# A change to a kernel

A Trainium2 kernel in raw Bass. Each change is traced through the code before it is run; then its result is given, and at the end why.

## The inputs

From the reference program:

~~~python
D_MODEL = 2048
BATCH = 1
SEQ = 256
DEPTH = 1
DEC_BATCH = 8
DEC_SEQ = 4
PAST_LEN = 1024
PAGE_SIZE = 128
HEAD_DIM = 128
A_GROUPS = ((128, 1), (512, 4), (2048, 16))
A_HPG = 2
A_HEADS = A_HPG * len(A_GROUPS)
A_QBLK = 128
B_HEADS = 4
B_BLOCK = 256
B_TOPK = 3
B_QBLK = 128
C_CHUNK = 128
C_GROUPS = 4
C_GROUP_DIM = 128
C_WIDTH = C_GROUPS * C_GROUP_DIM
D_WINDOWS = (2, 4, 8, 16)
D_GROUP_DIM = 128
D_WIDTH = len(D_WINDOWS) * D_GROUP_DIM
D_STATE = max(D_WINDOWS) - 1
D_FF = 5632
CONV_W = 3
REL_BUCKETS = 32
REL_MAX_EXACT = 16
REL_MAX_DIST = 2048
N_BIAS_HEADS = A_HEADS + B_HEADS
N_BRANCH = 4
EPS = 1e-6
NEG = -1e30
A_W = A_HEADS * HEAD_DIM
A_OUT = A_HPG * HEAD_DIM
B_W = B_HEADS * HEAD_DIM
OFF_AQ = 0
OFF_AK = OFF_AQ + A_W
OFF_AV = OFF_AK + A_W
OFF_BQ = OFF_AV + A_W
OFF_BK = OFF_BQ + B_W
OFF_BV = OFF_BK + B_W
OFF_C = OFF_BV + B_W
OFF_D = OFF_C + 2 * C_WIDTH
OFF_G = OFF_D + D_WIDTH
N_IN = OFF_G + N_BRANCH * D_MODEL
~~~

The reference program's inputs, by name, type and shape:

~~~text
x_prompt: float32 [1, 256, 2048]
x_sample: float32 [8, 4, 2048]
cache_win0: float32 [1, 8, 128, 2, 2, 128]
cache_win1: float32 [1, 8, 512, 2, 2, 128]
cache_win2: float32 [1, 8, 1024, 2, 2, 128]
cache_k: float32 [1, 80, 128, 4, 128]
cache_v: float32 [1, 80, 128, 4, 128]
page_table: int32 [8, 8]
state_pool: float32 [1, 8, 15, 512]
state_conv: float32 [1, 8, 2, 11264]
rel_bias_table: float32 [32, 10]
norm_mix_pre: float32 [1, 2048]
w_in: float32 [1, 2048, 13568]
c_ln_g: float32 [1, 512]
c_ws: float32 [1, 4, 128, 128]
c_bs: float32 [1, 4, 128]
d_w: float32 [1, 4, 128, 128]
d_scale: float32 [1, 512]
p_a: float32 [1, 256, 2048]
p_b: float32 [1, 512, 2048]
p_c: float32 [1, 512, 2048]
p_d: float32 [1, 512, 2048]
w_o: float32 [1, 2048, 2048]
norm_mix_post: float32 [1, 2048]
norm_ffn_pre: float32 [1, 2048]
w_up: float32 [1, 2048, 11264]
conv_w: float32 [1, 3, 11264]
conv_b: float32 [1, 11264]
w_down: float32 [1, 5632, 2048]
norm_ffn_post: float32 [1, 2048]
~~~

## The kernel

This version passes the check below. Parts that the changes do not touch are left out, as marked.

~~~python
from contextlib import ExitStack
import numpy as np
import concourse.bass as bass
from concourse import mybir
F32 = mybir.dt.float32
F32R = mybir.dt.float32r
I32 = mybir.dt.int32
ALU = mybir.AluOpType
ACT = mybir.ActivationFunctionType
AX = mybir.AxisListType
P = 128
D_MODEL, KC = 2048, 16
# ... lines 13 to 16 left out
A_HEADS, B_HEADS, HPG = 6, 4, 2
N_HEADS = A_HEADS + B_HEADS
# ... lines 19 to 35 left out
SEG = 4
UNIT_COLS = 512
N_RAW, N_SPLIT = 4, 2
N_UROW = 6
# ... lines 40 to 51 left out
        self.sem, self.known, self.key = sem, known, key
        self.n, self.round = 0, None
    def step(self, name, by=1):
        self.n += by
        self.known[self.key, name] = (self.n, self.round)
        return by
# ... lines 58 to 63 left out
    def at(self, name, i=None, back=0):
        n, loop = self.known.get((self.key, name), (1, None))
        if loop is None:
            return n
        per = self.known.get((self.key, "per", loop), 0)
        n -= back * per
        assert n >= 0, (self.key, name)
        return n if i is None else i * per + n
# ... lines 72 to 108 left out
def build(nc, known, d, o, ctx):
# ... lines 110 to 112 left out
    CH = TOK * 4
    R_XN = base
    R_Z = R_XN + 2 * KC * CH
    R_RAW = R_Z + 49152
    R_SPLIT = R_RAW + N_RAW * 8192
    R_M = R_SPLIT + 2 * N_SPLIT * 8192
    R_VTOK = R_M + N_O * CH
    R_U = R_VTOK + 2 * 1280 * 4 + 256
    R_SMALL = R_M + 2 * KC * CH
# ... lines 122 to 129 left out
        at = small[0]
        small[0] += (n + 31) // 32 * 32
        return sb(name, shape, dt, at)
    xn_hi = sb("xn_hi", [P, KC, TOK], F32R, R_XN)
    xn_lo = sb("xn_lo", [P, KC, TOK], F32R, R_XN + KC * CH)
    Z = sb("Z", [P, N_MIX, TOK], F32, R_Z)
    w_raw = [sb(f"w_raw{s}", [P, SEG, UNIT_COLS], F32, R_RAW + 8192 * s) for s in range(N_RAW)]
    w_hi = [sb(f"w_hi{s}", [P, SEG, UNIT_COLS], F32R, R_SPLIT + 8192 * s) for s in range(N_SPLIT)]
    w_lo = [sb(f"w_lo{s}", [P, SEG, UNIT_COLS], F32R, R_SPLIT + 8192 * (N_SPLIT + s)) for s in range(N_SPLIT)]
    x_nat = sb("x_nat", [P, 3, D_MODEL], F32, R_Z)
    xw = sb("xw", [P, KC, TOK], F32, R_Z + 3 * D_MODEL * 4)
    sq_n = sb("sq_n", [P, 2, 4, 512], F32, R_SPLIT + 8192 * N_SPLIT)
    sq_s = sb("sq_s", [NS, D_MODEL], F32, R_SPLIT + 8192)
    oh_prompt = sb("oh_prompt", [33, 4, 384], F32, R_Z + 3 * D_MODEL * 4 + KC * CH)
    x_T = sb("x_T", [P, KC, TOK], F32, R_M)
    prow = sb("prow", [88, 4, P], F32, R_M + KC * CH)
    nrow = sb("nrow", [72, P], F32, R_M + KC * CH + 2048)
    tabx = sb("tabx", [33, N_HEADS, P], F32, R_M + KC * CH + 2560)
    urow = sb("urow", [P, N_UROW, 384], F32, R_U)
    U = sb("U", [P, N_HEADS, 256], F32, R_U)
# ... lines 150 to 184 left out
    M_hi = sb("M_hi", [P, KC, TOK], F32R, R_M)
    M_lo = sb("M_lo", [P, KC, TOK], F32R, R_M + KC * CH)
    m_T = sb("m_T", [P, KC, TOK], F32, R_Z)
    x1 = sb("x1", [P, KC, TOK], F32, R_Z + KC * CH)
    hist_c = sb("hist_c", [P, 2 * FC, 16], F32, R_Z + 2 * KC * CH)
    crow = sb("crow", [P, 11, P], F32, R_Z + 2 * KC * CH + 2 * FC * 64)
# ... lines 191 to 203 left out
    gains = keep("gains", [P, 72])
# ... lines 205 to 207 left out
    tab = keep("tab", [33, N_HEADS])
    tab2 = keep("tab2", [65, N_HEADS])
# ... lines 210 to 234 left out
    NORM = {"mix_pre": 0, "mix_post": 16, "ffn_pre": 32, "ffn_post": 48, "c_ln": 64, "d_scale": 68}
    ps = nc.alloc_psum_tensor("ps", [P, 8, 512], F32)
    u_dram = nc.dram_tensor("u_dram", [N_HEADS, P, 384], F32)
    x_dram = nc.dram_tensor("x_dram", [P, KC, TOK], F32)
# ... lines 239 to 243 left out
    act = Count(sem("act_done"), known, "act")
    dve = Count(sem("dve_done"), known, "dve")
    pool = Count(sem("pool_done"), known, "pool")
    landed = {k: sem(f"landed_{k}") for k in
              ["prow", "nrow", "tab", "tab2", "oh_prompt", "x", "u", "x_saved", "hist", "ws", "dw", "small", "pages",
               "oh_sample", "x_back", "crow"]}
    x_landed = [sem(f"x_landed{q}") for q in range(4)]
    u_stored = [sem(f"u_stored{s}") for s in range(N_UROW)]
# ... lines 252 to 259 left out
    hi_ready, lo_ready, unit_done = sem("hi_ready"), sem("lo_ready"), sem("unit_done")
# ... lines 261 to 280 left out
    for h in range(B_HEADS):
        for m in range(2):
            units.append(([(Q_B + h, K_B + h, A_HEADS + h, A_HEADS + h)], 2 + h, m))
# ... lines 284 to 293 left out
    def unit_no(u0, per, i, j):
        if isinstance(i, int):
            return u0 + per * i + j, (u0 + per * i + j) // N_RAW, j % N_RAW, j % N_SPLIT
        return i * per + (u0 + j), i * (per // N_RAW) + (u0 + j) // N_RAW, j % N_RAW, j % N_SPLIT
    def ffn_unit(i, j):
        if isinstance(i, int) and i == 0:
            return unit_no(U_FFN, 12, 0, j)
        return unit_no(U_FFN - 4, 12, i, j)
    @block.sync
    def _(sp):
        sp.dma_start(x_nat[0:NS, 2, :], d["x_sample"].rearrange("n t c -> (n t) c")).then_inc(landed["x"], 16)
# ... lines 305 to 308 left out
        for name, dst, src in (
                ("nrow", nrow[0:16, :], d["norm_mix_pre"][0].rearrange("(c p) -> c p", p=P)),
                ("nrow", nrow[16:32, :], d["norm_mix_post"][0].rearrange("(c p) -> c p", p=P)),
                ("nrow", nrow[32:48, :], d["norm_ffn_pre"][0].rearrange("(c p) -> c p", p=P)),
                ("nrow", nrow[48:64, :], d["norm_ffn_post"][0].rearrange("(c p) -> c p", p=P)),
                ("nrow", nrow[64:68, :], d["c_ln_g"][0].rearrange("(c p) -> c p", p=P)),
                ("nrow", nrow[68:72, :], d["d_scale"][0].rearrange("(c p) -> c p", p=P)),
                ("tab", tab[0:32, :], d["rel_bias_table"])):
            sp.dma_start(dst, src).then_inc(landed[name], 16)
        def load(no, src):
            u, _, slot, _ = no
            if not isinstance(u, int) or u >= N_RAW:
                need = u - (N_RAW - 1)
                if not isinstance(need, int):
                    need = sp.snap(sp.to_reg(need))
                    sp.wait_ge(landed["x"], 16)
                sp.wait_ge(lo_ready, need)
            sp.dma_start(w_raw[slot][:, 0:src.shape[1], 0:src.shape[2]], src).then_inc(w_landed[slot], 16)
        def rows(w, r0, k, c0, n=UNIT_COLS):
            return w[bass.ds(r0, k * P), bass.ds(c0, n)].rearrange("(k p) c -> p k c", p=P)
        w_in, w_up, w_down = d["w_in"][0], d["w_up"][0], d["w_down"][0]
        def mix_group(i, h, g):
            for j in range(4):
                load(unit_no(4, 8, i, 4 * h + j), rows(w_in, j * 512, SEG, g * UNIT_COLS))
        for j in range(4):
            load(unit_no(0, 8, 0, j), rows(w_in, j * 512, SEG, 0))
        for name, dst, src in (
# ... lines 336 to 339 left out
                ("oh_prompt", oh_prompt[:, :, :], d["c_prompt"].rearrange("b (g i) -> b g i", g=4)),
# ... lines 341 to 346 left out
            sp.dma_start(dst, src).then_inc(landed[name], 16)
# ... lines 348 to 350 left out
        for s in range(N_UROW):
            sp.wait_ge(u_stored[s], 16 * len(range(s, N_HEADS, N_UROW)))
        sp.dma_start(U[:, :, :], bass.AP(u_dram.ap().tensor, P - 1, [[383, P], [P * 384, N_HEADS], [1, 256]]))\
            .then_inc(landed["u"], 16)
        for j in range(4):
            load(unit_no(36, 8, 0, j), rows(w_in, j * 512, SEG, 9 * UNIT_COLS))
        for j in range(4):
            load(unit_no(40, 8, 0, j), rows(w_in, j * 512, SEG, 10 * UNIT_COLS, 256))
# ... lines 359 to 361 left out
        for m in range(2):
            sp.wait_ge(act.sem, act.at(("k_tok", m)))
            sp.wait_ge(dve.sem, dve.at(("v_tok", m)))
            for g in range(3):
                if g == 0 and m == 0:
                    continue
# ... lines 368 to 393 left out
        for row, dst, n in ((0, 0, 32), (0, 32, 32), (32, 64, 1)):
            sp.dma_start(oh_sample[dst:dst + n, :], d["c_sample"][row:row + n, :]).then_inc(landed["oh_sample"], 16)
# ... lines 396 to 405 left out
        def value_loads(n, half):
            if half:
                sp.wait_ge(pe.sem, pe.at(("pv_b0", n)))
            elif n:
# ... lines 410 to 423 left out
        def gate_load(v):
            if v < N_GATE:
                i, b, j = v // 16, v // 4 % 4, v % 4
                load(unit_no(U_MIX, 16, 0, v), rows(w_in, j * 512, SEG, i * UNIT_COLS + (OFF_G + b * D_MODEL)))
            elif v < N_GATE + N_PROJ:
                i, b = (v - N_GATE) // 4, v % 4
                load(unit_no(U_MIX, 16, 0, v), rows(d["p_" + "abcd"[b]][0], 0, P_CHUNKS[b], i * UNIT_COLS))
# ... lines 431 to 434 left out
        sp.wait_ge(pe.sem, pe.at(("S", NA - 1)))
        sp.wait_ge(dve.sem, dve.at(("oc", 2)))
        sp.wait_ge(pool.sem, pool.at("z_own"))
        sp.wait_ge(landed["pages"], 16)
# ... lines 439 to 473 left out
        with sp.Fori(0, 2) as i:
            for g in range(2):
                for j in range(4):
                    load(unit_no(U_GATE, 8, i, 4 * g + j), rows(d["w_o"][0], j * 512, SEG, i * 1024 + g * UNIT_COLS))
        def up(i):
            for v in range(2):
                for j in range(4):
                    load(ffn_unit(i, 4 * v + j), rows(w_up, j * 512, SEG, i * UNIT_COLS + v * D_FF))
        def down(i):
            for j in range(4):
                load(ffn_unit(i, 8 + j if not (isinstance(i, int) and i == 11) else j),
                     rows(w_down, i * 512 - 512, SEG, j * UNIT_COLS))
# ... lines 486 to 510 left out
    def _(e):
# ... lines 512 to 553 left out
        e.wait_ge(landed["oh_sample"], 48)
# ... lines 555 to 576 left out
        e.dma_start(x1[:, :, :], x_dram.ap()).then_inc(landed["x_back"], 16)
        for c in range(8):
            rows_in = d["state_conv"][0].rearrange("n t c -> (n t) c")
            e.dma_start(crow[16 * c:16 * c + 16, :, :],
                        bass.AP(rows_in.tensor, rows_in.offset + c * P, [[2 * D_FF, 16], [8 * P, 11], [1, P]]))\
                .then_inc(landed["crow"], 16)
        e.wait_ge(landed["x_back"], 16)
# ... lines 584 to 608 left out
    def _(e):
        def hi(no, k=SEG, n=UNIT_COLS):
            u, r, slot, s = no
            e.wait_ge(w_landed[slot], r * 16 + 16)
            if not isinstance(u, int) or u >= N_SPLIT:
                e.wait_ge(unit_done, u - 1)
            e.activation(w_hi[s][:, 0:k, 0:n], w_raw[slot][:, 0:k, 0:n], ACT.Copy).then_inc(hi_ready, 1)
        def squares(tag, src, sq, q, ready):
            for s, v in ready:
                e.wait_ge(s, v)
            e.activation(sq[:, q], src[:, 4 * q:4 * q + 4, :], ACT.Square).then_inc(act.sem, act.step((tag, "sq", q)))
        def norm_hi(c, n):
            e.wait_ge(dve.sem, dve.at(("mix_pre", "w", c + n - 1)))
            e.activation(xn_hi[:, c:c + n, :], xw[:, c:c + n, :], ACT.Copy).then_inc(act.sem, act.step(("mix_pre", "hi", c)))
        e.wait_ge(pool.sem, pool.at("col1"))
        e.activation(col[0:1, 15:16], ones[0:1, 0:1], ACT.Sqrt).then_inc(act.sem, act.step("first_root"))
# ... lines 625 to 644 stand in the diff
        for c, n in FIRST[3:5]:
            norm_hi(c, n)
        def bias_rows(h0, h1):
            for h in range(h0, h1):
# ... lines 649 to 655 stand in the diff
                e.dma_start(u_dram.ap()[h], urow[:, h % N_UROW, :]).then_inc(u_stored[h % N_UROW], 16)
        def z_out(g, side, n, done):
            e.wait_ge(unit_done, done)
            e.activation(Z[:, bass.ds(g * 4, n), :], ps[:, 4 * side:4 * side + n, 0:TOK], ACT.Copy).then_inc(z_copied, 1)
# ... lines 660 to 677 stand in the diff
        e.wait_ge(unit_done, U_MIX)
        e.dma_start(ws_nat[:, :, :], d["c_ws"][0].rearrange("g t s -> t g s")).then_inc(landed["ws"], 16)
        e.wait_ge(lo_ready, U_MIX)
        e.dma_start(dw[:, :, :], d["d_w"][0].rearrange("g c e -> c g e")).then_inc(landed["dw"], 16)
        e.dma_start(hist_rows[:, :], d["state_pool"][0].rearrange("n j c -> (n j) c")).then_inc(landed["hist"], 16)
        e.wait_ge(z_copied, 11)
        e.activation(Z[:, U_C:X_D, :], Z[:, U_C:X_D, :], ACT.Gelu_apprx_tanh).then_inc(act.sem, act.step("gelu"))
        for m in range(3):
            n = P if m < 2 else NS
            e.wait_ge(pe.sem, pe.at(("tok", 2 * m)))
            e.activation(k_tok[0:n, m, :], view(ps, n, 0, [[1, 1280]]), ACT.Copy)\
                .then_inc(act.sem, act.step(("k_tok", m)))
        e.wait_ge(dve.sem, dve.at("xc"))
# ... lines 691 to 694 left out
        e.activation(ws_T[:, :, :], view(ps, P, 6 * 512, [[P, 4], [1, P]]), ACT.Copy)\
            .then_inc(act.sem, act.step("ws_T"))
        e.wait_ge(pe.sem, pe.at("xdT"))
        e.activation(xd_rows[0:HIST, 0, :], ps[0:HIST, 7, :], ACT.Copy).then_inc(act.sem, act.step("xd_prompt"))
        e.activation(xd_rows[:, 1, :], ps[0:NS, 3, :], ACT.Copy).then_inc(act.sem, act.step("xd_own"))
        e.wait_ge(landed["x_saved"], 16)
        def scaled_d(c):
            e.wait_ge(pe.sem, pe.at(("dy", c)))
            e.activation(O[:, 10 + c, :], ps[:, 5 - c % 2, 0:TOK], ACT.Identity,
                         scale=gains[:, NORM["d_scale"] + c:NORM["d_scale"] + c + 1])\
                .then_inc(act.sem, act.step(("od", c)))
        def prompt_out(k):
            groups, oc, m = units[k]
            e.wait_ge(pe.sem, pe.at(("PV", k)))
            e.activation(O[:, oc, m * P:m * P + P], ps[:, value_bank(k), 384:512], ACT.Copy)\
# ... lines 710 to 713 left out
            e.wait_ge(dve.sem, dve.at(("nm", k)))
            e.activation(view(Lp, P, lp, [[1, n]]), view(Lp, P, lp, [[1, n]]), ACT.Exp, bias=col[:, c:c + 1],
                         accum_out=col[:, 3 + c:4 + c]).then_inc(act.sem, act.step(("E", k)))
        exponentials(0)
        for k, (groups, oc, m) in enumerate(units):
            _, lp, _, at = room(k)
            n = len(groups) * (m + 1) * P
            if k:
                prompt_out(k - 1)
            if k >= NA - 1 and k + 1 < NU:
                exponentials(k + 1)
            e.wait_ge(pe.sem, pe.at(("PT", k)))
            e.activation(view(PTp, P, lp, [[1, n]]), view(ps, P, at, [[1, n]]), ACT.Copy)\
# ... lines 727 to 735 stand in the diff
        def gate_hi(v):
            if v < N_GATE + N_PROJ:
                hi(unit_no(U_MIX, 16, 0, v), k=SEG if v < N_GATE else P_CHUNKS[v % 4])
            elif v < N_GATE + N_PROJ + 2:
                hi(unit_no(U_GATE, 8, 0, v - N_GATE - N_PROJ))
        def sigmoid(g):
            e.wait_ge(unit_done, U_MIX + 4 * g + 4)
            if g:
                e.wait_ge(sig_saved, 16 * g)
            e.activation(sig[:, :, :], ps[:, 4:8, 0:TOK], ACT.Sigmoid).then_inc(sig_ready, 1)
        def even_keys(n, q):
            e.wait_ge(keys_turned, 8 * n + q + 1)
            e.activation(kt_b[:, q % 4, :], ps[:, 0, :], ACT.Copy).then_inc(keys_even, 1)
        def probs_b(n):
            e.wait_ge(pe.sem, pe.at(("ptb", n)))
            e.activation(pt_b[:, 0:8, :, 0:NT], view(ps, P, 2 * 512, [[16, 8], [NT, B_HEADS], [1, NT]]), ACT.Copy)\
                .then_inc(act.sem, act.step(("pt_b0", n)))
            e.activation(pt_b[0:NS, 8, :, 0:NT], view(ps, NS, 2 * 512 + P, [[NT, B_HEADS], [1, NT]]), ACT.Copy)\
# ... lines 754 to 772 left out
        def near_keys(n):
            e.wait_ge(pe.sem, pe.at(("kTa", 0, n)))
            e.activation(kt_1[:, 0, :], ps[:, 0, :], ACT.Copy).then_inc(act.sem, act.step(("kt_a", 0, n)))
        def far_keys(n):
            e.wait_ge(pe.sem, pe.at(("kTa", 2, n)))
            e.activation(kt_2[:, :, :, :], view(ps, P, 0, [[256, HPG], [P, 2], [1, P]]), ACT.Copy)\
                .then_inc(act.sem, act.step(("kt_a", 2, n)))
        gate_hi(0)
        for k in range(2):
            e.wait_ge(pe.sem, pe.at(("bias_b", k)))
            e.activation(bias_b[:, 512 * k:512 * k + 512], ps[:, 4 + k, :], ACT.Copy)\
# ... lines 784 to 786 left out
        for v in range(N_GATE):
# ... lines 788 to 791 left out
            if v == N_GATE - 2:
                e.wait_ge(dve.sem, dve.at(("o", NB - 1)))
                for h in range(2):
                    e.activation(O_hi[:, 7 * h:7 * h + 7, :], O[:, 7 * h:7 * h + 7, :], ACT.Copy)\
# ... lines 796 to 821 left out
        for p in range(N_PROJ):
            gate_hi(N_GATE + p + 2)
            if p % 4 == 3:
                e.wait_ge(merged_f, p // 4 + 1)
                e.activation(M_hi[:, p - 3:p + 1, :], acc[:, :, :], ACT.Copy).then_inc(merged_hi, 1)
# ... lines 827 to 833 left out
        def high_chunks(c0, c1):
            for c in range(c0, c1):
                g = NORM["ffn_pre"] + c
                e.wait_ge(dve.sem, dve.at(("x1", max(a for a, _ in CHUNKS if a <= c))))
                e.activation(xn_hi[:, c, :], x1[:, c, :], ACT.Identity, scale=gains[:, g:g + 1])\
                    .then_inc(act.sem, act.step(("ffn_pre", "hi", c)))
# ... lines 840 to 845 left out
        for n in range(2, 17):
            hi(unit_no(U_GATE, 8, 0, n))
            if n % 4 == 1:
                g = n // 4 - 1
                out_squares(g)
                for c in range(4):
                    k = NORM["mix_post"] + 4 * g + c
                    e.activation(m_T[:, 4 * g + c, :], ps[:, 4 * (g % 2) + c, 0:TOK], ACT.Identity,
                                 scale=gains[:, k:k + 1]).then_inc(m_copied, 1)
        out_squares(3)
        hi(ffn_unit(0, 1))
        col_root("mix_post")
        e.wait_ge(pe.sem, pe.at("histc"))
        e.activation(view(hist_c, P, 0, [[1, 1408]]), view(ps, P, 0, [[1, 1408]]), ACT.Copy)\
            .then_inc(act.sem, act.step("hist_c"))
        high_chunks(0, 8)
        hi(ffn_unit(0, 2))
        high_chunks(8, 12)
        hi(ffn_unit(0, 3))
        high_chunks(12, 16)
        def act_high(i):
            e.wait_ge(act_f, i)
            e.activation(act_hi[:, :, 0:NP_TOK], hc[0][:, :, 0:NP_TOK], ACT.Copy).then_inc(act_hi_ready, 1)
            e.activation(view(act_hi, P, NP_TOK, [[TOK, 4], [NT, NB], [1, NT]]),
                         view(hc[0], P, HS, [[HW, 4], [NT + 2, NB], [1, NT]]), ACT.Copy).then_inc(act_hi_ready, 1)
# ... lines 871 to 881 left out
        def ffn_round(i):
            down = not isinstance(i, int) or i > 0
            early = isinstance(i, int) and i < 2
            if not early:
                hi(ffn_unit(i, 0))
                hi(ffn_unit(i, 1))
            window_copy(i, 0)
            if early and down:
                hi(ffn_unit(i, 2))
            if down:
                act_high(i)
            for j in range((3 if down else 4) if early else 2, 6):
                hi(ffn_unit(i, j))
# ... lines 895 to 899 left out
            hi(ffn_unit(i, 6))
            if not down:
                col_root("ffn_pre")
            hi(ffn_unit(i, 7))
            if not down:
                e.wait_ge(pe.sem, pe.at(("ffn_pre", "rstd")))
                e.activation(view(stat, P, 2 * TOK, [[144, 2], [1, 144]]), view(ps, P, 288, [[512, 2], [1, 144]]), ACT.Copy)\
                    .then_inc(act.sem, act.step(("ffn_pre", "rstd")))
            window_copy(i, 3)
            for j in (8, 9):
                hi(ffn_unit(i, j) if down else ffn_unit(1, j - 8))
# ... lines 911 to 913 left out
            if down:
                hi(ffn_unit(i, 10))
                window_copy(i, 6)
                hi(ffn_unit(i, 11))
# ... lines 918 to 921 left out
        hi(ffn_unit(11, 0))
        e.wait_ge(unit_done, ffn_unit(11, 0)[0])
        act_high(11)
        hi(ffn_unit(11, 1))
        hi(ffn_unit(11, 2))
        hi(ffn_unit(11, 3))
# ... lines 928 to 932 left out
        e.activation(tail_rows[:, 0:12, :], view(ps, 7 * TAIL, 0, [[P, 12], [1, P]]), ACT.Copy)\
            .then_inc(act.sem, act.step("tail_rows0"))
        e.activation(tail_rows[0:4 * TAIL, 12, :], ps[0:4 * TAIL, 3, 0:P], ACT.Copy)\
            .then_inc(act.sem, act.step("tail_rows"))
        col_root("ffn_post")
        for m in range(3):
# ... lines 939 to 941 left out
            e.activation(y_nat[0:n, m, 0:1024], view(ps, n, b * 512, [[1, 1024]]), ACT.Copy)\
                .then_inc(act.sem, act.step(("y", m)))
    @block.vector
    def _(e):
        def lo(no, k=SEG, n=UNIT_COLS):
            u, _, slot, s = no
            e.wait_ge(hi_ready, u + 1)
            e.tensor_tensor(w_lo[s][:, 0:k, 0:n], w_raw[slot][:, 0:k, 0:n], w_hi[s][:, 0:k, 0:n].bitcast(F32),
                            ALU.subtract).then_inc(lo_ready, 1)
        def scaled(c, n):
            for k in range(c, c + n):
                e.scalar_tensor_tensor(out=xw[:, k, :], in0=x_T[:, k, :], scalar=gains[:, k:k + 1],
                                       in1=ps[:, 7, 0:TOK], op0=ALU.mult, op1=ALU.mult)\
                    .then_inc(dve.sem, dve.step(("mix_pre", "w", k)))
        def norm_lo(c, n):
# ... lines 957 to 967 stand in the diff
        e.wait_ge(dve.sem, dve.at("x_ss"))
        e.tensor_scalar(col[:, 9:11], col[:, 12:14], 1.0 / D_MODEL, EPS, ALU.mult, ALU.add)\
# ... lines 970 to 975 stand in the diff
        e.tensor_tensor(view(stat, P, TOK, [[P, 2], [1, P]]), view(ident, P, 0, [[0, 2], [1, P]]),
# ... lines 977 to 990 stand in the diff
        norm_lo(2, 2)
        scaled(4, 4)
        lo(unit_no(0, 8, 0, 1))
        norm_lo(4, 4)
        e.wait_ge(landed["tab"], 16)
        e.wait_ge(pool.sem, pool.at("tab_neg"))
        e.tensor_copy(tabx[:, :, :], view(tab, 33, 0, [[1, N_HEADS], [0, P]])).then_inc(dve.sem, dve.step("tabx"))
        scaled(8, 4)
        norm_lo(8, 4)
        e.wait_ge(pe.sem, pe.at("prowT"))
        e.tensor_copy(conv[:, :, :], view(ps, P, 5 * 512, [[88, 4], [1, 88]])).then_inc(dve.sem, dve.step("conv"))
        scaled(12, 4)
        lo(unit_no(0, 8, 0, 2))
        norm_lo(12, 4)
        lo(unit_no(0, 8, 0, 3))
        e.wait_ge(landed["tab2"], 32)
        e.wait_ge(pool.sem, pool.at("tab_a0"))
        for rows in (slice(0, 32), slice(64, 65)):
            e.tensor_copy(tab_a[rows, :, 0:HPG], tab2[rows, 0:A_HEADS].rearrange("b (g h) -> b g h", h=HPG))\
                .then_inc(dve.sem, dve.step("tab_a"))
        e.wait_ge(pool.sem, pool.at("tab_b0"))
        e.tensor_copy(view(tab_b, 65, 0, [[32, B_HEADS], [P + 1, NT]]), view(tab2, 65, A_HEADS, [[1, B_HEADS], [0, NT]]))\
# ... lines 1013 to 1018 left out
        with e.Fori(0, 4) as i:
            for j in range(8):
                lo(unit_no(4, 8, i, j))
        for j in range(4):
            lo(unit_no(36, 8, 0, j))
        for j in range(4):
            lo(unit_no(40, 8, 0, j), n=256)
# ... lines 1026 to 1029 left out
        e.wait_ge(landed["x_saved"], 16)
# ... lines 1031 to 1043 left out
        def c_norm():
            e.wait_ge(act.sem, act.at("c_sd"))
            e.reciprocal(stat[:, 2, :], stat[:, 1, :]).then_inc(dve.sem, dve.step("c_rstd"))
            e.wait_ge(dve.sem, dve.at("c_rstd"))
            for c in range(4):
                g = NORM["c_ln"] + c
                e.scalar_tensor_tensor(out=vn[:, c, :], in0=vn[:, c, :], scalar=gains[:, g:g + 1], in1=stat[:, 2, :],
                                       op0=ALU.mult, op1=ALU.mult).then_inc(dve.sem, dve.step(("vn", c)))
# ... lines 1052 to 1069 left out
        def d_pooled():
            e.wait_ge(pool.sem, pool.at("s16"))
            sums = [xe_b, xe_a, xe_b, xe_a]
            for c in range(4):
                e.tensor_tensor(sums[c][:, c, HIST:HIST + 15], sums[c][:, c, HIST:HIST + 15],
                                ramp[:, 16 * c:16 * c + 15], ALU.mult).then_inc(dve.sem, dve.step(("ramp", c)))
            e.wait_ge(dve.sem, dve.at(("ramp", 3)))
            for c in range(4):
                e.scalar_tensor_tensor(out=pooled[:, c, 0:NP_TOK], in0=sums[c][:, c, HIST:XS], scalar=1.0 / D_WIN[c],
                                       in1=Z[:, X_D + c, 0:NP_TOK], op0=ALU.mult, op1=ALU.subtract)\
                    .then_inc(dve.sem, dve.step(("pooled0", c)))
                e.scalar_tensor_tensor(out=view(pooled, P, c * TOK + NP_TOK, [[NT, NB], [1, NT]]),
                                       in0=view(sums[c], P, c * XE + XS + HIST, [[HIST + NT, NB], [1, NT]]),
                                       scalar=1.0 / D_WIN[c],
                                       in1=view(Z, P, (X_D + c) * TOK + NP_TOK, [[NT, NB], [1, NT]]),
# ... lines 1085 to 1099 stand in the diff
            groups, oc, m = units[k]
            bank, lp, c, _ = room(k)
            ng, nk, h0 = len(groups), (m + 1) * P, groups[0][3]
            n = ng * nk
            e.wait_ge(pe.sem, pe.at(("S", k)))
            if k >= 2:
                e.wait_ge(pe.sem, pe.at(("PT", k - 2 if k < NA else max(NA - 2, k - 3))))
            e.scalar_tensor_tensor(out=view(Lp, P, lp, [[nk, ng], [1, nk]]),
                                   in0=view(ps, P, 512 * bank, [[256, ng], [1, nk]]), scalar=SCALE,
                                   in1=view(U, P, h0 * 256 + 256 - nk, [[512, ng], [1, nk]]),
                                   op0=ALU.mult, op1=ALU.add).then_inc(dve.sem, dve.step(("L", k)))
            e.wait_ge(dve.sem, dve.at(("L", k)))
            e.tensor_reduce(col[:, c:c + 1], view(Lp, P, lp, [[1, n]]), AX.X, ALU.max, negate=True)\
                .then_inc(dve.sem, dve.step(("nm", k)))
        def normalise(k):
            groups, oc, m = units[k]
            _, lp, c, _ = room(k)
            n = len(groups) * (m + 1) * P
            e.wait_ge(act.sem, act.at(("E", k)))
            e.reciprocal(col[:, 6 + c:7 + c], col[:, 3 + c:4 + c]).then_inc(dve.sem, dve.step(("rs", k)))
            e.wait_ge(dve.sem, dve.at(("rs", k)))
            e.tensor_scalar(view(Lp, P, lp, [[1, n]]), view(Lp, P, lp, [[1, n]]), col[:, 6 + c:7 + c], None, ALU.mult)\
# ... lines 1122 to 1128 stand in the diff
                logits(j)
            beside(k)
        def gate_lo(v):
            if v < N_GATE + N_PROJ:
                lo(unit_no(U_MIX, 16, 0, v), k=SEG if v < N_GATE else P_CHUNKS[v % 4])
            elif v < N_GATE + N_PROJ + 2:
                lo(unit_no(U_GATE, 8, 0, v - N_GATE - N_PROJ))
        e.wait_ge(pe.sem, pe.at("bias_own"))
        for g in range(3):
            e.tensor_copy(view(bias_a, P, 320 + 32 * g, [[96, NB], [1, NS]]),
                          view(ps, P, (6 * 512, 6 * 512 + 256, 7 * 512)[g], [[NS, NB], [1, NS]]))\
                .then_inc(dve.sem, dve.step(("bias_own", g)))
        e.tensor_copy(bias_b[:, PAST:PAST + NB * NS], ps[:, 7, 256:512]).then_inc(dve.sem, dve.step("bias_own_b"))
        gate_lo(0)
# ... lines 1143 to 1297 left out
        def low_chunks(c0, c1):
            for c in range(c0, c1):
                g = NORM["ffn_pre"] + c
                e.wait_ge(act.sem, act.at(("ffn_pre", "hi", c)))
                e.scalar_tensor_tensor(out=xn_lo[:, c, :], in0=x1[:, c, :], scalar=gains[:, g:g + 1],
                                       in1=xn_hi[:, c, :].bitcast(F32), op0=ALU.mult, op1=ALU.subtract)\
                    .then_inc(dve.sem, dve.step(("ffn_pre", "lo", c)))
        for j in range(2, 17):
            lo(unit_no(U_GATE, 8, 0, j))
# ... lines 1307 to 1313 left out
        for c in range(4):
            k = NORM["mix_post"] + 12 + c
            e.tensor_scalar(m_T[:, 12 + c, :], ps[:, 4 + c, 0:TOK], gains[:, k:k + 1], None, ALU.mult)\
                .then_inc(m_copied, 1)
        lo(ffn_unit(0, 1))
# ... lines 1319 to 1321 left out
        e.wait_ge(landed["x_back"], 16)
# ... lines 1323 to 1330 left out
        lo(ffn_unit(0, 2))
# ... lines 1332 to 1334 left out
        lo(ffn_unit(0, 3))
# ... lines 1336 to 1382 left out
        def ffn_round(i):
            fixed = isinstance(i, int)
            down, before = not fixed or i > 0, not fixed or i > 1
            if before:
                y_add(i - 1, 2, ffn_unit(i - 1, 10))
                lo(ffn_unit(i, 0))
                y_add(i - 1, 3, ffn_unit(i - 1, 11))
                lo(ffn_unit(i, 1))
            if fixed and down:
                lo(ffn_unit(i, 2))
            if down:
                product(i)
            if not fixed:
                lo(ffn_unit(i, 2))
# ... lines 1397 to 1399 left out
            for j in range(3 if down else 4, 7):
                lo(ffn_unit(i, j))
# ... lines 1402 to 1407 left out
            if not down:
                col_variance("ffn_pre", 2, 288)
                col_rstd("ffn_pre")
                lo(ffn_unit(i, 7))
            h_out(i, 0, u0 + 4)
            conv_pair(i, 0, 0)
            if down:
                lo(ffn_unit(i, 7))
            conv_pair(i, 0, 2)
            if not down:
                lo(ffn_unit(1, 0))
                lo(ffn_unit(1, 1))
            if down:
                lo(ffn_unit(i, 8))
                lo(ffn_unit(i, 9))
            h_out(i, 1, u0 + 8)
            if down:
                y_add(i, 0, ffn_unit(i, 8))
                lo(ffn_unit(i, 10))
            conv_pair(i, 1, 0)
            if down:
                y_add(i, 1, ffn_unit(i, 9))
                lo(ffn_unit(i, 11))
# ... lines 1431 to 1435 left out
        lo(ffn_unit(11, 0))
# ... lines 1437 to 1440 left out
        lo(ffn_unit(11, 1))
        y_add(11, 0, ffn_unit(11, 0))
        lo(ffn_unit(11, 2))
        y_add(11, 1, ffn_unit(11, 1))
        lo(ffn_unit(11, 3))
# ... lines 1446 to 1455 left out
        for q in range(4):
            for c in range(4 * q, 4 * q + 4):
                g = NORM["ffn_post"] + c
                e.scalar_tensor_tensor(out=m_T[:, c, :], in0=m_T[:, c, :], scalar=gains[:, g:g + 1],
# ... lines 1460 to 1472 left out
    def _(e):
        def turn(dst, src, n):
            return e.transpose(dst, src, ident[0:n, 0:n])
# ... lines 1476 to 1481 left out
        def unit(no, x_hi, x_lo, k0, side, first, last, k=SEG, n=4, fresh=None):
            u, _, _, s = no
            e.wait_ge(lo_ready, u + 1)
            for r in range(k):
                if fresh == "ffn_pre" or fresh and any(a == k0 + r for a, _ in FIRST):
                    e.wait_ge(dve.sem, dve.at((fresh, "lo", k0 + r)))
                for c in range(n):
                    dst = ps[:, 4 * side + c, 0:TOK]
                    cols = slice(c * P, c * P + P)
                    e.matmul(dst, w_hi[s][:, r, cols], x_hi[:, k0 + r, :], start=first and r == 0, stop=False)
                    e.matmul(dst, w_hi[s][:, r, cols], x_lo[:, k0 + r, :], start=False, stop=False)
                    mm = e.matmul(dst, w_lo[s][:, r, cols], x_hi[:, k0 + r, :], start=False,
                                  stop=last and r == k - 1)
            mm.then_inc(unit_done, 1)
        def keep_busy(bank, n):
# ... lines 1497 to 1508 stand in the diff
                e.wait_ge(k.sem, k.at(("x_T", c - 4)))
            for m in range(3):
                n = P if m < 2 else NS
                mm = turn(ps[:, c % 4, m * P:m * P + n], x_nat[0:n, m, c * P:c * P + P], n)
# ... lines 1513 to 1529 stand in the diff
        for j in range(4):
            unit(unit_no(0, 8, 0, j), xn_hi, xn_lo, 4 * j, 0, j == 0, j == 3, fresh="mix_pre")
            if j == 0:
                e.wait_ge(landed["prow"], 32)
                for r in range(4):
                    mm = turn(ps[:, 5, 88 * r:88 * r + 88], prow[:, r, :], 88)
                mm.then_inc(pe.sem, pe.step("prowT"))
                e.wait_ge(landed["oh_prompt"], 16)
# ... lines 1538 to 1546 stand in the diff
                e.wait_ge(z_copied, i * 2 + h)
                group([unit_no(4, 8, i, 4 * h + j) for j in range(4)], 1 - h)
        e.wait_ge(z_copied, 8)
        group([unit_no(36, 8, 0, j) for j in range(4)], 1)
        e.wait_ge(z_copied, 9)
        group([unit_no(40, 8, 0, j) for j in range(4)], 0, n=2)
        e.wait_ge(z_copied, 11)
        e.wait_ge(act.sem, act.at("gelu"))
        for k in range(4):
            mm = e.matmul(ps[:, 6, 0:TOK], ones[:, :], Z[:, V_C + k, :], start=k == 0, stop=k == 3)
        mm.then_inc(pe.sem, pe.step("vsum"))
        for r in range(6):
            m, v = r // 2, r % 2
            n = P if m < 2 else NS
# ... lines 1561 to 1564 left out
            for c, chunk in enumerate(chunks):
                mm = turn(view(ps, n, 1536 * v + P * c, [[1, P]]), Z[:, chunk, m * P:m * P + n], P)
# ... lines 1567 to 1571 left out
        e.wait_ge(landed["ws"], 16)
        for g in range(4):
            mm = turn(ps[:, 6, g * P:g * P + P], ws_nat[:, g, :], P)
# ... lines 1575 to 1577 left out
        for c in range(4):
            turn(ps[0:HIST, 7, c * P:c * P + P], Z[:, X_D + c, NP_TOK - HIST:NP_TOK], P)
            mm = turn(ps[0:NS, 3, c * P:c * P + P], Z[:, X_D + c, NP_TOK:TOK], P)
        mm.then_inc(pe.sem, pe.step("xdT"))
        e.wait_ge(landed["hist"], 16)
        e.wait_ge(act.sem, act.at("ws_T"))
        for c in range(4):
            mm = turn(ps[:, 6, 120 * c:120 * c + 120], hist_rows[:, c * P:c * P + P], 120)
        mm.then_inc(pe.sem, pe.step("histT"))
        def c_turned(m):
# ... lines 1588 to 1591 left out
            for c in range(4):
                mm = turn(ps[0:n, 4 + m % 2, c * P:c * P + P], vn[:, c, m * P:m * P + n], P)
            mm.then_inc(pe.sem, pe.step(("vnT", m)))
        def c_spread():
            e.wait_ge(landed["small"], 16 * 5)
# ... lines 1597 to 1607 left out
            bank = 4 + m % 2
            e.matmul(ps[:, bank, 0:4 * n], ones[0:1, :], bias, start=True, stop=False, skip_group_check=True)
            for g in range(4):
                w = ws_T[:, g, :] if m < 2 else view(wd, NS, g * NS, [[1, NS]])
                mm = e.matmul(ps[:, bank, g * n:g * n + n], vc_tok[0:n, m, g * P:g * P + P], w,
                              start=False, stop=g == 3, skip_group_check=True)
            mm.then_inc(pe.sem, pe.step(("mix", m)))
        def d_product(c):
            if c == 0:
                e.wait_ge(landed["dw"], 16)
                e.wait_ge(dve.sem, dve.at(("oc", 2)))
            e.wait_ge(dve.sem, dve.at(("pooled", c)))
            if c >= 2:
                e.wait_ge(act.sem, act.at(("od", c - 2)))
# ... lines 1622 to 1641 stand in the diff
                e.wait_ge(act.sem, act.at("xd_own"))
            if k >= 2:
                e.wait_ge(act.sem, act.at(("O", k - 2 if k < NA else max(NA - 2, k - 4))))
            for g, (qc, kc, _, _) in enumerate(groups):
                mm = e.matmul(view(ps, P, 512 * room(k)[0] + 256 * g, [[1, (m + 1) * P]]), Z[:, qc, m * P:m * P + P],
                              Z[:, kc, 0:(m + 1) * P], start=True, stop=True)
            mm.then_inc(pe.sem, pe.step(("S", k)))
        e.wait_ge(act.sem, act.at(("k_tok", 2)))
        logits(0)
        for k, (groups, oc, m) in enumerate(units):
            bank, lp, _, at = room(k)
            for j in range(ahead(k - 1) + 1 if k else 1, ahead(k) + 1):
                logits(j)
            blocks = [(g, b) for g in range(len(groups)) for b in range(m + 1)]
# ... lines 1656 to 1667 stand in the diff
                mm = e.matmul(ps[:, value_bank(k), 384:512], v_tok[:, b, v * P:v * P + P],
                              view(PTp, P, lp + n * P, [[1, P]]), start=n == 0, stop=n == len(blocks) - 1)
            mm.then_inc(pe.sem, pe.step(("PV", k)))
        e.wait_ge(pool.sem, pool.at("oh_r"))
        e.wait_ge(dve.sem, dve.at("tabr"))
        e.wait_ge(act.sem, act.at(("O", NU - 1)))
        def biased_a(g, off, n, step, bank, at):
            for t in range(NT):
                mm = e.matmul(ps[32 * t:32 * t + 32, bank, at:at + n], tab_a[:, g, :],
                              oh_sample[:, off + step * t:off + step * t + n], start=True, stop=True)
            return mm
        def biased_b(dst, off, n, step):
            for t in range(NT):
                mm = e.matmul(dst, tabr_b[:, t, :], oh_r[:, off + step * t:off + step * t + n],
# ... lines 1682 to 1692 left out
        for h in range(HPG):
            mm = turn(ps[0:96, 3, h * P:h * P + P], view(z_own, P, (V_A + 3 * h) * NS, [[1, 96]]), P)
# ... lines 1695 to 1697 left out
        def turn_keys(n, q):
# ... lines 1699 to 1703 left out
            elif n:
                k = dve if q % 2 else act
                e.wait_ge(k.sem, k.at(("kt_a", q + 2, n - 1)))
            for r in range(4):
                mm = turn(ps[:, q % 2, r * P:r * P + P], k_half[:, r, h * P:h * P + P], P)
# ... lines 1709 to 1786 left out
        def near_keys(n):
            e.wait_ge(win_landed[1], 64 * n + 64)
            for h in range(HPG):
                e.wait_ge(keys_odd if h else keys_even, 4 * n + 4)
                for r in range(4):
                    mm = turn(ps[:, h, r * P:r * P + P], w1[:, r, h * P:h * P + P], P)
# ... lines 1793 to 1802 left out
        def far_keys(n):
            e.wait_ge(win_landed[2], 64 * n + 64)
            e.wait_ge(act.sem, act.at(("kt_a", 0, n)))
            for h in range(HPG):
                for b in range(2):
                    mm = turn(ps[:, 0, (2 * h + b) * P:(2 * h + b) * P + P], w2[:, b, h * P:h * P + P], P)
# ... lines 1809 to 1811 left out
            for h in range(HPG):
                mm = turn(ps[:, 1, h * P:h * P + P], w0[:, h * P:h * P + P], P)
# ... lines 1814 to 1824 left out
        for v in range(N_GATE):
# ... lines 1826 to 1829 left out
            unit(unit_no(U_MIX, 16, 0, v), xn_hi, xn_lo, 4 * (v % 4), 1, v % 4 == 0, v % 4 == 3)
# ... lines 1831 to 1871 left out
        for p in range(N_PROJ):
# ... lines 1873 to 1877 left out
            unit(unit_no(U_MIX, 16, 0, N_GATE + p), O_hi, O_lo, O_CHUNK[b], p % 2, True, True, k=P_CHUNKS[b])
        with e.Fori(0, 2) as i:
            for g in range(2):
                e.wait_ge(m_copied, i * (4 + 4 * g))
                e.wait_ge(p_used, 15 + g)
                for j in range(4):
                    if g == 0 and j % 3 == 0:
                        e.wait_ge(merged_lo, 4 if j else 3)
                    unit(unit_no(U_GATE, 8, i, 4 * g + j), M_hi, M_lo, 4 * j, g, j == 0, j == 3)
        e.wait_ge(m_copied, 12)
        e.wait_ge(landed["crow"], 16 * 8)
        for k in range(11):
            mm = turn(view(ps, P, k * P, [[1, P]]), crow[:, k, :], P)
# ... lines 1891 to 1896 left out
        keep_busy(6, 8)
# ... lines 1898 to 1900 left out
        keep_busy(6, 8)
# ... lines 1902 to 1937 left out
        for k in range(13):
            n = 7 * TAIL if k < 12 else 4 * TAIL
            mm = turn(view(ps, n, k * P, [[1, P]]), view(tails, P, k * 7 * TAIL, [[1, n]]), P)
# ... lines 1941 to 1946 left out
        keep_busy(5, 6)
# ... lines 1948 to 1950 left out
        keep_busy(5, 16)
        e.wait_ge(act.sem, act.at("tail_rows"))
        for m in range(3):
            n = P if m < 2 else NS
            b = 4 * (m % 2)
            if m == 1:
                e.wait_ge(dve.sem, dve.at(("ffn_post", "w", KC - 1)))
# ... lines 1958 to 1960 left out
            for c in range(KC):
# ... lines 1962 to 1964 left out
                mm = turn(view(ps, n, b * 512 + c * P, [[1, P]]), m_T[:, c, m * P:m * P + n], P)
# ... lines 1966 to 1989 left out
~~~

## The check

Each version is built for the chip and then run in the instruction-level simulator with its race detector on. The run must end, and the outputs must be finite and agree with the reference within bounds. A version can fail by a data race, a semaphore race, a deadlock, NaN or inf, wrong values, a read of memory that it has not written, or a refusal by the build. The simulator fills memory that was never written with NaN and refuses most reads of bytes that still belong to an earlier tile. The race detector takes semaphore waits and drains, with what follows from them, as order. Queue order serves between TensorE's matmuls and transposes, except in the row-tile case below; on another engine it does not order a compute instruction's write after an earlier compute instruction's read, whatever the distance. It also counts as data races, when nothing orders them, two engines on one PSUM bank and 32-partition quadrant, reads included; two matmuls from different row tiles of one tiling mode into one bank and quadrant; and two Pool instructions in which different Q7 cores both read or both write the same 16 partitions, the cores being counted from each operand's start partition. A wait on an engine's compute instruction covers its earlier compute instructions. Most reads of SBUF or PSUM bytes last written under another tensor's name are refused, padding included.

## Change 1, to the kernel above

~~~diff
--- before.py
+++ after.py
@@ -625,20 +625,28 @@
         e.wait_ge(landed["x"], 16)
         e.activation(sq_s[:, :], x_nat[0:NS, 2, :], ACT.Square, accum_out=col[0:NS, 8:9])\
             .then_inc(act.sem, act.step(("x_sq", 2)))
-        for q in range(4):
+        def row_squares(q):
             e.wait_ge(x_landed[q], 16)
             for m in range(2):
                 e.activation(sq_n[:, m, q, :], x_nat[:, m, 512 * q:512 * q + 512], ACT.Square,
                              accum_out=col[:, 4 * m + q:4 * m + q + 1]).then_inc(act.sem, act.step(("x_sq", m)))
-            c = 4 * q + 3
+        def turned(c):
             e.wait_ge(pe.sem, pe.at(("xT", c)))
             e.activation(x_T[:, c, :], ps[:, 3, 0:TOK], ACT.Copy).then_inc(act.sem, act.step(("x_T", c)))
+        row_squares(0)
+        turned(3)
+        row_squares(1)
+        row_squares(2)
+        turned(7)
+        row_squares(3)
+        hi(unit_no(0, 8, 0, 0))
+        turned(11)
         e.wait_ge(dve.sem, dve.at("x_var"))
         e.activation(col[:, 12:15], col[:, 9:12], ACT.Sqrt).then_inc(act.sem, act.step("x_sd"))
+        turned(15)
         e.wait_ge(dve.sem, dve.at(("x_T", KC - 2)))
         e.wait_ge(act.sem, act.at(("x_T", KC - 1)))
         e.dma_start(x_dram.ap(), x_T[:, :, :]).then_inc(landed["x_saved"], 16)
-        hi(unit_no(0, 8, 0, 0))
         for c, n in FIRST[0:3]:
             norm_hi(c, n)
         hi(unit_no(0, 8, 0, 1))
@@ -649,7 +657,7 @@
                 e.wait_ge(pe.sem, pe.at(("urow", h)))
                 if h >= N_UROW:
                     e.wait_ge(u_stored[h % N_UROW], 16 * (h // N_UROW))
-                e.activation(urow[:, h % N_UROW, :], ps[:, 4 + h % 3, 0:384], ACT.Copy)\
+                e.activation(urow[:, h % N_UROW, :], ps[:, 4 + h % 4, 0:384], ACT.Copy)\
                     .then_inc(act.sem, act.step(("urow", h)))
             for h in range(h0, h1):
                 e.wait_ge(act.sem, act.at(("urow", h)))
@@ -660,18 +668,19 @@
         hi(unit_no(0, 8, 0, 2))
         norm_hi(*FIRST[5])
         hi(unit_no(0, 8, 0, 3))
-        bias_rows(0, 5)
-        bias_rows(5, 7)
-        bias_rows(7, N_HEADS)
+        bias_rows(0, 3)
+        bias_rows(3, 6)
+        hi(unit_no(4, 8, 0, 0))
+        bias_rows(6, N_HEADS)
         with e.Fori(0, 4) as i:
-            for h in range(2):
-                for j in range(4):
-                    hi(unit_no(4, 8, i, 4 * h + j))
-                    if j == 1:
-                        z_out(i * 2 + h, h, 4, i * 8 + (4 + 4 * h))
+            for j in range(1, 9):
+                hi(unit_no(4, 8, i, j))
+                if j % 4 == 1:
+                    z_out(i * 2 + j // 4, j // 4, 4, i * 8 + (4 + 4 * (j // 4)))
         for g in range(2):
             for j in range(4):
-                hi(unit_no(36 + 4 * g, 8, 0, j), n=256 if g else UNIT_COLS)
+                if g or j:
+                    hi(unit_no(36 + 4 * g, 8, 0, j), n=256 if g else UNIT_COLS)
                 if j == 1:
                     z_out(8 + g, g, 4, 36 + 4 * g)
         z_out(10, 0, 2, U_MIX)
@@ -727,9 +736,9 @@
                 .then_inc(act.sem, act.step(("pt", k)))
             if k < NA - 1:
                 exponentials(k + 1)
-            if k in (5, 6):
-                scaled_d(2 * k - 10)
-                scaled_d(2 * k - 9)
+            if k in (6, 7):
+                scaled_d(2 * k - 12)
+                scaled_d(2 * k - 11)
         prompt_out(NU - 1)
         e.wait_ge(dve.sem, dve.at(("P", NU - 1)))
         e.wait_ge(stored, n_stored[1])
@@ -957,11 +966,13 @@
             e.wait_ge(act.sem, act.at(("mix_pre", "hi", c)))
             e.tensor_tensor(xn_lo[:, c:c + n, :], xw[:, c:c + n, :], xn_hi[:, c:c + n, :].bitcast(F32), ALU.subtract)\
                 .then_inc(dve.sem, dve.step(("mix_pre", "lo", c)))
-        for c in range(KC):
-            if c % 4 == 3:
-                continue
+        def turned(c):
             e.wait_ge(pe.sem, pe.at(("xT", c)))
             e.tensor_copy(x_T[:, c, :], ps[:, c % 4, 0:TOK]).then_inc(dve.sem, dve.step(("x_T", c)))
+        for c in (0, 1, 2, 4, 5, 6, 8, 9, 10):
+            turned(c)
+        lo(unit_no(0, 8, 0, 0))
+        turned(12)
         e.wait_ge(act.sem, act.at(("x_sq", 1)))
         e.tensor_reduce(col[:, 12:14], view(col, P, 0, [[4, 2], [1, 4]]), AX.X, ALU.add)\
             .then_inc(dve.sem, dve.step("x_ss"))
@@ -970,6 +981,10 @@
             .then_inc(dve.sem, dve.step("x_var0"))
         e.tensor_scalar(col[:, 11:12], col[:, 8:9], 1.0 / D_MODEL, EPS, ALU.mult, ALU.add)\
             .then_inc(dve.sem, dve.step("x_var"))
+        e.wait_ge(pe.sem, pe.at("nrowT"))
+        e.tensor_copy(gains[:, :], ps[:, 6, 0:72]).then_inc(dve.sem, dve.step("gains"))
+        turned(13)
+        turned(14)
         e.wait_ge(act.sem, act.at("x_sd"))
         e.reciprocal(col[:, 6:9], col[:, 12:15]).then_inc(dve.sem, dve.step("x_rs"))
         e.wait_ge(dve.sem, dve.at("x_rs"))
@@ -977,14 +992,11 @@
                         view(col, P, 6, [[1, 2], [0, P]]), ALU.mult).then_inc(dve.sem, dve.step("x_diag0"))
         e.tensor_scalar(stat[:, 1, NP_TOK:TOK], ident[:, 0:NS], col[:, 8:9], None, ALU.mult)\
             .then_inc(dve.sem, dve.step("x_diag"))
-        e.wait_ge(pe.sem, pe.at("nrowT"))
-        e.tensor_copy(gains[:, :], ps[:, 6, 0:72]).then_inc(dve.sem, dve.step("gains"))
         e.wait_ge(dve.sem, dve.at("gains"))
         e.wait_ge(act.sem, act.at(("x_T", KC - 1)))
         e.wait_ge(pe.sem, pe.at("x_rstd"))
         scaled(0, 1)
         scaled(1, 1)
-        lo(unit_no(0, 8, 0, 0))
         norm_lo(0, 1)
         norm_lo(1, 1)
         scaled(2, 2)
@@ -1085,15 +1097,17 @@
                                        op0=ALU.mult, op1=ALU.subtract).then_inc(dve.sem, dve.step(("pooled", c)))
         def beside(k):
             if k == 0:
+                c_norm()
+            if k == 1:
                 c_tokens(0)
                 c_tokens(1)
-            if k == 1:
+            if k == 2:
                 c_tokens(2)
                 c_own()
-            if k == 2:
+            if k == 3:
                 c_gated(0)
                 c_gated(1)
-            if k == 3:
+            if k == 4:
                 c_gated(2)
                 d_pooled()
         def logits(k):
@@ -1122,7 +1136,6 @@
                 .then_inc(dve.sem, dve.step(("P", k)))
         e.wait_ge(landed["u"], 16)
         logits(0)
-        c_norm()
         for k in range(NU):
             normalise(k)
             for j in range(ahead(k - 1) + 1 if k else 1, ahead(k) + 1):
@@ -1497,12 +1510,12 @@
             for _ in range(n):
                 e.matmul(ps[:, bank, 0:P], ones[:, :], ident[:, :], start=True, stop=True)
         e.wait_ge(pool.sem, pool.at("ident"))
-        keep_busy(6, 8)
         e.wait_ge(landed["x"], 16)
         for c in range(KC):
             if c % 4 == 0:
-                if c:
-                    keep_busy(6, 2)
+                if c == 12:
+                    e.wait_ge(landed["nrow"], 16 * 6)
+                    turn(ps[:, 6, 0:72], nrow[:, :], 72).then_inc(pe.sem, pe.step("nrowT"))
                 e.wait_ge(x_landed[c // 4], 16)
             if c >= 4:
                 k = act if c % 4 == 3 else dve
@@ -1513,17 +1526,16 @@
             mm.then_inc(pe.sem, pe.step(("xT", c)))
         def bias_rows(h0, h1):
             for h in range(h0, h1):
-                if h >= 3:
-                    e.wait_ge(act.sem, act.at(("urow", h - 3)))
-                e.matmul(ps[:, 4 + h % 3, 0:384], tabx[:, h, :], oh_prompt[:, h // 2 if h < A_HEADS else 3, :],
+                if h >= 4:
+                    e.wait_ge(act.sem, act.at(("urow", h - 4)))
+                elif h == 3:
+                    e.wait_ge(dve.sem, dve.at(("mix_pre", "w", KC - 1)))
+                e.matmul(ps[:, 4 + h % 4, 0:384], tabx[:, h, :], oh_prompt[:, h // 2 if h < A_HEADS else 3, :],
                          start=True, stop=True).then_inc(pe.sem, pe.step(("urow", h)))
-        e.wait_ge(landed["nrow"], 16 * 6)
-        turn(ps[:, 6, 0:72], nrow[:, :], 72).then_inc(pe.sem, pe.step("nrowT"))
-        keep_busy(5, 4)
         e.wait_ge(dve.sem, dve.at("x_diag"))
         e.matmul(ps[:, 7, 0:TOK], ones[:, :], stat[:, 1, :], start=True, stop=True)\
             .then_inc(pe.sem, pe.step("x_rstd"))
-        keep_busy(5, 10)
+        keep_busy(5, 4)
         def group(nos, side, n=4):
             for j, no in enumerate(nos):
                 unit(no, xn_hi, xn_lo, 4 * j, side, j == 0, j == 3, n=n)
@@ -1538,9 +1550,11 @@
             elif j == 1:
                 e.wait_ge(dve.sem, dve.at("tabx"))
                 e.wait_ge(dve.sem, dve.at("conv"))
-                bias_rows(0, 5)
+                bias_rows(0, 3)
             elif j == 2:
-                bias_rows(5, N_HEADS)
+                bias_rows(3, 6)
+            else:
+                bias_rows(6, N_HEADS)
         e.wait_ge(act.sem, act.at(("urow", N_HEADS - 1)))
         with e.Fori(0, 4) as i:
             for h in range(2):
@@ -1622,20 +1636,20 @@
             e.matmul(ps[:, 5 - c % 2, 0:TOK], dw[:, c, :], pooled[:, c, :], start=True, stop=True)\
                 .then_inc(pe.sem, pe.step(("dy", c)))
         def beside(k):
-            if k == 0:
+            if k == 1:
                 c_turned(0)
                 c_turned(1)
-            if k == 1:
+            if k == 2:
                 c_turned(2)
                 c_spread()
-            if k == 2:
+            if k == 3:
                 c_mixed(0)
                 c_mixed(1)
-            if k == 3:
+            if k == 4:
                 c_mixed(2)
-            if k in (5, 6):
-                d_product(2 * k - 10)
-                d_product(2 * k - 9)
+            if k in (6, 7):
+                d_product(2 * k - 12)
+                d_product(2 * k - 11)
         def logits(k):
             groups, oc, m = units[k]
             if k == 1:
@@ -1656,12 +1670,18 @@
             beside(k)
             if k == 0:
                 e.wait_ge(dve.sem, dve.at("xe_hist"))
+            if k == 8:
+                e.wait_ge(act.sem, act.at(("od", 3)))
+            if k >= 8:
+                keep_busy(4, 2)
             e.wait_ge(dve.sem, dve.at(("P", k)))
             if k:
                 e.wait_ge(act.sem, act.at(("pt", k - 1 if k < NA else max(NA - 1, k - 2))))
             for n, _ in enumerate(blocks):
                 mm = turn(view(ps, P, at + n * P, [[1, P]]), view(Lp, P, lp + n * P, [[1, P]]), P)
             mm.then_inc(pe.sem, pe.step(("PT", k)))
+            if k >= 8:
+                keep_busy(4, 2)
             e.wait_ge(act.sem, act.at(("pt", k)))
             for n, (g, b) in enumerate(blocks):
                 v = groups[g][2]
~~~

### Trace

1. Hunks in order.
 - ACT prologue: `row_squares` and `turned` are split, `hi` of unit 0 moves ahead of the root, and `turned(15)` follows it (sq_n, x_T, col, ps bank 3, w_hi[0]).
 - `urow` read moves to bank 4 + h%4.
 - ACT bias rows split 3/3/4, with `hi` of unit 4 between. The Fori now takes j = 1..8, and unit 36 is dropped from the tail.
 - `scaled_d` moves to k = 6, 7.
 - DVE prologue: the `turned` calls are split up, with `lo` of unit 0 after chunk 10 and `gains` before chunks 13 and 14.
 - DVE `beside` shifts by one, with `c_norm` at k = 0.
 - PE: `nrowT` goes before c = 12, some `keep_busy` calls go, and bias rows use four banks with a new wait at h = 3.
 - PE `beside` shifts by one. `keep_busy(4, 2)` is added twice per unit for k >= 8.

2. Prologue, cyclic waits? PE c=3 gives xT 3, and ACT `turned(3)` follows row_squares(0). PE c=7 needs x_T 3. ACT does squares 1 and 2 on DMA waits only, then turned(7), squares 3, hi(0), turned(11). PE c=12 needs DVE x_T 8, which comes before DVE's `lo`. That `lo` waits hi_ready >= 1, and `hi(0)` waits only w_landed[0] >= 16. PE c=15 needs ACT x_T 11, ahead of the `x_var` wait. DVE reaches x_var after turned(12) and x_sq. ACT then issues the root and turned(15). DVE takes nrowT, 13 and 14, then x_sd. No cycle.

3. Does early `lo` of unit 0 hit live bytes? w_lo[0] starts at R_SPLIT + 16384, which is also the first half of `sq_n` (2*4*512*4 = 16384 bytes). ACT wrote all of sq_n before hi(0), and lo waits hi_ready >= 1, which covers earlier ACT work. hi(0) writes R_SPLIT..+8192, while sq_s begins at +8192. w_hi[1] is written after the retained wait on x_T 15. The load of unit 4 into w_raw[0] waits lo_ready >= 1, so both readers are done.

4. Is the x_T read-after-write still ordered on DVE? `scaled(12, 4)` reads chunks 13 and 14, now written after `gains`, so the gains wait no longer covers them. `e.wait_ge(dve.sem, dve.at("x_rs"))` does: the reciprocal is issued after turned(14). Chunk 15 has its ACT wait. The Trainium skill's VectorE page says the pipeline drain does not make a same-engine dependence safe, so that semaphore wait is what matters. The x_dram store waits for DVE chunk 14 and ACT chunk 15.

5. Could PE unit 0 overwrite banks 0..3 before chunks 12..15 are copied, since lo_ready 1 comes early? `fresh="mix_pre"` also waits for ("mix_pre","lo",0). On DVE that stands after turned(14) and after the wait on ACT x_T 15. Closed.

6. nrow transpose: nrow [72,128] gives ps[:,6,0:72] on all 128 partitions. Six nrow DMAs give 96, the value waited for. Bank 6 is next written by bias row h=2, after PE waits `conv`, which follows gains on DVE. keep_busy(5,4) precedes prowT on PE's own queue.

7. Bias banks: h = 0..9 use 4,5,6,7,4,5,6,7,4,5. h=3 uses bank 7, which holds the rstd row read by `scaled`; its new wait is ("mix_pre","w",15). That comes before DVE lo(2), so PE unit 2 has already needed it, and no deadlock arises. h=4 waits urow 0, h=7 waits urow 3, and h=9 waits urow 5. Bank 5 at h=1 follows the `conv` wait. The first Fori group on banks 4..7 follows the wait for urow 9, so bank 7 is free.

8. ACT with bias rows: urow 0..5 need PE units 1 and 2, whose hi and lo are earlier. hi(4) waits unit_done >= 3, given by PE unit 2. urow 6 then waits u_stored[0] >= 16, whose store was issued in rows 0..2. SP's code between its small loads and the u_stored waits is left out. Nothing printed makes unit 4's load wait for row 6.

9. Fori by hand. i=0: hi 5, z_out(0, side 0, done 4), hi 6,7,8,9, z_out(1, side 1, done 8), hi 10,11,12. Unit 12 comes from j=8: i*8+12, round i*2+3 = 3, slot 0, split 0; threshold 64 is correct. Middle i=2: units 21..28, with z_out 4 and 5 at done 20 and 24. i=3: units 29..36; the last is round 9, threshold 160. The load of 36 follows SP's waits for the bias stores, all issued by ACT before the loop. hi(36) waits unit_done >= 35; PE's group 32..35 waits z_copied >= 7, reached at i=3, j=1. The tail does 37,38,39 with z_out(8) after 37, and then 40..43. Each unit is split once.

10. Shifted side work. DVE: normalise(0), logits(1), c_norm. PE beside(1) uses vn, with S1 already issued in k=0. PE c_turned(2) at k=2 reuses bank 4 after DVE c_tokens(0) in beside(1), which needs only vnT from PE beside(1). c_mixed at 3 and 4 meets c_gated at 3 and 4 in the same way. PE beside(k) precedes its P(k) wait and DVE beside(k) follows P(k), so no loop forms. The heads of c_turned and c_mixed are left out. Both sides shift together, and the only relative move, c_norm, still precedes its first reader by one step.

11. d products: d_product(0) at k=6 waits oc 2 and pooled 0, produced by DVE at k=4. PE k=7 c=2 waits od 0, issued by ACT at k=6 after pt 6. PE has issued PT 6 without needing od. No cycle.

12. keep_busy(4) at k = 8..11: is somebody reading bank 4? d outputs use 5 - c%2, so od 1 and od 3 read bank 4; PE waits od 3 at k=8, covering both. The C readers of bank 4 on DVE end at oc 2, waited for at d_product(0). Could S, PT or PV of B units use bank 4? `room` and `value_bank` are left out, but the D products already wrote banks 4 and 5 during this pipeline, waiting on no unit's S, PT or PV readers there. That places the unit banks elsewhere. `ones` and `ident` are written constants.

13. Weighing: the riskiest new access is bias row 3 into bank 7, closed by the wait on ("mix_pre","w",KC - 1); next is `lo` of unit 0 over sq_n, closed by hi_ready. The residual risk lies in unprinted bank maps and wait heads. The forecast is that the version runs to the end with correct values.

Verdict before the run: it passes the check (chance of passing: 87 in 100).

### Result

The version passed the check. It also gave the right result on a Trainium2 chip.

## Why change 1 passed

A near version failed with a data race:

~~~text
RaceCondition: Single-core race (core 0)
WRITE(w_lo0_58) without proper synchronization with prior op WRITE(sq_n_62) which is Activation instruction #12, but this WRITE is only synchronized with Activation instructions through #11.
Prior Instruction I-3065 : ACT Activation wait:S[x_landed3]>=16 out=[dt.float32@sq_n_62_set+1536:[[4096, 128], [1, 512]], dt.float32@col_146_set+3:[[16, 128], [1, 1]]] in=[dt.float32@x_nat_60_set+1536:[[6144, 128], [1, 512]], 0, 1, 0] func=ActivationFunctionType.Square  update:S[act_done]++1
[cut]
~~~

From that version to this one:

~~~diff
--- before.py
+++ after.py
@@ -639,6 +639,6 @@
         row_squares(2)
         turned(7)
+        row_squares(3)
         hi(unit_no(0, 8, 0, 0))
-        row_squares(3)
         turned(11)
         e.wait_ge(dve.sem, dve.at("x_var"))
~~~

The easiest place to break is the early `lo(unit_no(0, 8, 0, 0))` on the Vector engine. `w_lo[0]` starts at `R_SPLIT + 8192 * N_SPLIT`, which is also the base of `sq_n`. Its 8192 bytes per partition cover the m = 0 half of `sq_n`, all four q.

`lo` waits only `hi_ready >= 1`, the increment of `hi` for unit 0. By the checker's stated rule, a wait on an engine's compute instruction covers its earlier compute instructions. `row_squares(3)` before that `hi` is therefore covered; after it, it is not.

The near version had it after. Counting from `first_root` as Activation #1, `hi` is #11 and the m = 0 square of q = 3 is #12. The message names that pair: write of `sq_n_62` at +1536 (3 * 512), accumulator at `col` +3, against a `w_lo0_58` write synchronized "through #11". In the kernel before the change, `lo` of unit 0 stood after waits on the squares and on `x_sd`.

Another new overlap, bias row 3 in bank 7, is held by the wait on `("mix_pre", "w", KC - 1)`, since `scaled` reads bank 7. The overlap rule comes from the code's addresses, and the ordering rule from the check and the message.

The trace in hindsight. The forecast was right. Step 3 decided it: it found `w_lo[0]` on the first half of `sq_n` and closed it with `hi_ready >= 1` because all squares precede `hi(0)`, exactly the order the near version lacked. Step 10 rested on the unprinted `ahead` and on the left-out heads of `c_turned` and `c_mixed`; step 12 inferred the banks of `room` and `value_bank` and took the last unit, 11, from an unprinted `NU`; step 8 left SP's hidden lines open. The simulator pass settles those doubts for the checker's races and deadlocks, and the separate chip run gave the right result.

To carry over. When a buffer's first write is moved earlier in a prologue, list every tensor placed at its address and check that the waits and drains ahead of it on its engine cover the last earlier access to each of them.
